# Start of the kernel: the key/value weights move into one weight slot, the first query weight unit is prefetched into the other, and its high/low split is done in halves

A Trainium2 kernel in raw Bass, reviewed for correctness before it was run.

## The reference

~~~python
import jax, jax.numpy as jnp
from jax import lax
import numpy as np
D_MODEL = 1024
BATCH = 1
SEQ = 512
DEPTH = 2
CHUNK = 64
N_MIXERS = 2
EPS = 1e-6
A_HEADS = 16
A_HEAD_DIM = 64
A_KV_HEADS = 2
A_GROUP = A_HEADS // A_KV_HEADS
A_WINDOW = 128
A_WINDOW_CHUNKS = A_WINDOW // CHUNK
ROPE_THETA = 500000.0
ROPE_DIM = A_HEAD_DIM // 4
A_Q_COLS = A_HEADS * A_HEAD_DIM
A_KV_COLS = A_KV_HEADS * A_HEAD_DIM
A_IN_COLS = A_Q_COLS + 2 * A_KV_COLS
R_HEADS = 4
R_QK_DIM = D_MODEL // R_HEADS
R_V_DIM = 2 * D_MODEL // R_HEADS
R_ROT_BASE = 10000.0
R_QK_COLS = R_HEADS * R_QK_DIM
R_V_COLS = R_HEADS * R_V_DIM
R_IN_COLS = 2 * R_QK_COLS + 2 * R_V_COLS
D_FF = 2816
CONV_WIDTH = 3
N_A_LAYERS = (DEPTH + 1) // 2
N_B_LAYERS = DEPTH // 2
kernel_name = "hybrid_swa_sink_retention_convffn"
def rmsnorm(x, g):
    xf = x.astype(jnp.float32)
    y = xf * lax.rsqrt(jnp.mean(xf * xf, axis=-1, keepdims=True) + EPS)
    return (y * g.astype(jnp.float32)).astype(x.dtype)
def rotary(x, pos, base, rot_dim):
    half = rot_dim // 2
    inv_freq = base ** (-jnp.arange(half, dtype=jnp.float32) * 2.0 / rot_dim)
    ang = pos[:, None] * inv_freq[None, :]
    cos = jnp.cos(ang)[:, None, :].astype(x.dtype)
    sin = jnp.sin(ang)[:, None, :].astype(x.dtype)
    x1 = x[..., :half]
    x2 = x[..., half:rot_dim]
    return jnp.concatenate([x1 * cos - x2 * sin, x2 * cos + x1 * sin, x[..., rot_dim:]], axis=-1)
def swa_sink_attention(h, w_qkv, w_o, q_gain, k_gain, sinks):
    B, S, _ = h.shape
    nc = S // CHUNK
    qkv = h @ w_qkv
    q, k, v = jnp.split(qkv, [A_Q_COLS, A_Q_COLS + A_KV_COLS], axis=-1)
    q = q.reshape(B, S, A_HEADS, A_HEAD_DIM)
    k = k.reshape(B, S, A_KV_HEADS, A_HEAD_DIM)
    v = v.reshape(B, S, A_KV_HEADS, A_HEAD_DIM)
    q = rmsnorm(q, q_gain)
    k = rmsnorm(k, k_gain)
    pos = jnp.arange(S, dtype=jnp.float32)
    q = rotary(q, pos, ROPE_THETA, ROPE_DIM)
    k = rotary(k, pos, ROPE_THETA, ROPE_DIM)
    qb = q.reshape(B, nc, CHUNK, A_KV_HEADS, A_GROUP, A_HEAD_DIM)
    pad = A_WINDOW_CHUNKS - 1
    kp = jnp.pad(k.reshape(B, nc, CHUNK, A_KV_HEADS, A_HEAD_DIM), ((0, 0), (pad, 0), (0, 0), (0, 0), (0, 0)))
    vp = jnp.pad(v.reshape(B, nc, CHUNK, A_KV_HEADS, A_HEAD_DIM), ((0, 0), (pad, 0), (0, 0), (0, 0), (0, 0)))
    kb = jnp.concatenate([kp[:, j:j + nc] for j in range(A_WINDOW_CHUNKS)], axis=2)
    vb = jnp.concatenate([vp[:, j:j + nc] for j in range(A_WINDOW_CHUNKS)], axis=2)
    src_chunk = jnp.arange(nc)[:, None] - pad + jnp.arange(A_WINDOW_CHUNKS)[None, :]
    valid = jnp.repeat(src_chunk >= 0, CHUNK, axis=1)
    scores = jnp.einsum('bnqhgd,bnkhd->bnhgqk', qb, kb, preferred_element_type=jnp.float32)
    scores = scores * (A_HEAD_DIM ** -0.5)
    scores = jnp.where(valid[None, :, None, None, None, :], scores, jnp.float32(-1e30))
    sink = sinks.astype(jnp.float32).reshape(A_KV_HEADS, A_GROUP)[None, None, :, :, None, None]
    m = jnp.maximum(jnp.max(scores, axis=-1, keepdims=True), sink)
    p = jnp.exp(scores - m)
    probs = p / (jnp.sum(p, axis=-1, keepdims=True) + jnp.exp(sink - m))
    out = jnp.einsum('bnhgqk,bnkhd->bnqhgd', probs.astype(v.dtype), vb)
    return out.reshape(B, S, A_Q_COLS) @ w_o
def retention(h, w_in, w_o):
    B, S, _ = h.shape
    nc = S // CHUNK
    q, k, v, g = jnp.split(h @ w_in, [R_QK_COLS, 2 * R_QK_COLS, 2 * R_QK_COLS + R_V_COLS], axis=-1)
    q = q.reshape(B, S, R_HEADS, R_QK_DIM)
    k = k.reshape(B, S, R_HEADS, R_QK_DIM)
    v = v.reshape(B, S, R_HEADS, R_V_DIM)
    pos = jnp.arange(S, dtype=jnp.float32)
    q = rotary(q, pos, R_ROT_BASE, R_QK_DIM)
    k = rotary(k, pos, R_ROT_BASE, R_QK_DIM) * jnp.asarray(R_QK_DIM ** -0.5, dtype=k.dtype)
    dt = q.dtype
    log_gamma = jnp.log1p(-jnp.power(2.0, -5.0 - jnp.arange(R_HEADS, dtype=jnp.float32)))
    idx = jnp.arange(CHUNK, dtype=jnp.float32)
    intra = jnp.exp(log_gamma[:, None, None] * jnp.abs(idx[:, None] - idx[None, :])).astype(dt)
    q_dec = jnp.exp(log_gamma[:, None] * (idx + 1.0)).astype(dt)[None, :, :, None]
    k_dec = jnp.exp(log_gamma[:, None] * (CHUNK - 1.0 - idx)).astype(dt)[None, :, :, None]
    chunk_dec = jnp.exp(log_gamma * CHUNK).astype(dt)[None, :, None, None]
    def to_chunks(t):
        return t.reshape(B, nc, CHUNK, R_HEADS, t.shape[-1]).transpose(1, 0, 3, 2, 4)
    def step(state, inp):
        qi, ki, vi = inp
        s = jnp.einsum('bhqd,bhkd->bhqk', qi, ki) * intra
        o = jnp.einsum('bhqk,bhkv->bhqv', s, vi) + jnp.einsum('bhqd,bhdv->bhqv', qi, state) * q_dec
        state = state * chunk_dec + jnp.einsum('bhkd,bhkv->bhdv', ki * k_dec, vi)
        return state, o
    state0 = jnp.zeros((B, R_HEADS, R_QK_DIM, R_V_DIM), dt)
    _, o = lax.scan(step, state0, (to_chunks(q), to_chunks(k), to_chunks(v)))
    o = o.transpose(1, 0, 3, 2, 4).reshape(B, S, R_HEADS, R_V_DIM)
    of = o.astype(jnp.float32)
    o = (of * lax.rsqrt(jnp.mean(of * of, axis=-1, keepdims=True) + EPS)).astype(dt)
    return (jax.nn.silu(g) * o.reshape(B, S, R_V_COLS)) @ w_o
def conv_ffn(h, w_up, conv_w, conv_b, w_down):
    u = h @ w_up
    u = lax.conv_general_dilated(u, conv_w, window_strides=(1,), padding=[(CONV_WIDTH - 1, 0)],
                                 dimension_numbers=('NWC', 'WIO', 'NWC'),
                                 feature_group_count=2 * D_FF) + conv_b
    a, b = jnp.split(u, 2, axis=-1)
    return (jax.nn.gelu(a, approximate=False) * b) @ w_down
def setup_inputs(seed: int = 0) -> dict:
    key = jax.random.key(seed)
    ks = jax.random.split(key, 14)
    f32 = jnp.float32
    def w(k, shape, fan_in):
        return jax.random.normal(k, shape, f32) * (fan_in ** -0.5)
    return {
        "x": jax.random.normal(ks[0], (BATCH, SEQ, D_MODEL), f32),
        "norm1_g": 1.0 + 0.02 * jax.random.normal(ks[1], (DEPTH, D_MODEL), f32),
        "norm2_g": 1.0 + 0.02 * jax.random.normal(ks[2], (DEPTH, D_MODEL), f32),
        "attn_w_qkv": w(ks[3], (N_A_LAYERS, D_MODEL, A_IN_COLS), D_MODEL),
        "attn_w_o": w(ks[4], (N_A_LAYERS, A_Q_COLS, D_MODEL), A_Q_COLS),
        "attn_q_gain": 1.0 + 0.02 * jax.random.normal(ks[5], (N_A_LAYERS, A_HEAD_DIM), f32),
        "attn_k_gain": 1.0 + 0.02 * jax.random.normal(ks[6], (N_A_LAYERS, A_HEAD_DIM), f32),
        "attn_sinks": 0.5 * jax.random.normal(ks[7], (N_A_LAYERS, A_HEADS), f32),
        "ret_w_in": w(ks[8], (N_B_LAYERS, D_MODEL, R_IN_COLS), D_MODEL),
        "ret_w_o": w(ks[9], (N_B_LAYERS, R_V_COLS, D_MODEL), R_V_COLS),
        "ffn_w_up": w(ks[10], (DEPTH, D_MODEL, 2 * D_FF), D_MODEL),
        "ffn_conv_w": w(ks[11], (DEPTH, CONV_WIDTH, 1, 2 * D_FF), CONV_WIDTH),
        "ffn_conv_b": 0.01 * jax.random.normal(ks[12], (DEPTH, 2 * D_FF), f32),
        "ffn_w_down": w(ks[13], (DEPTH, D_FF, D_MODEL), D_FF),
    }
def reference(x, norm1_g, norm2_g, attn_w_qkv, attn_w_o, attn_q_gain, attn_k_gain, attn_sinks,
              ret_w_in, ret_w_o, ffn_w_up, ffn_conv_w, ffn_conv_b, ffn_w_down):
    for i in range(DEPTH):
        j = i // N_MIXERS
        h = rmsnorm(x, norm1_g[i])
        if i % N_MIXERS == 0:
            x = x + swa_sink_attention(h, attn_w_qkv[j], attn_w_o[j], attn_q_gain[j], attn_k_gain[j], attn_sinks[j])
        else:
            x = x + retention(h, ret_w_in[j], ret_w_o[j])
        h = rmsnorm(x, norm2_g[i])
        x = x + conv_ffn(h, ffn_w_up[i], ffn_conv_w[i], ffn_conv_b[i], ffn_w_down[i])
    return x
_drawn_inputs = setup_inputs
def setup_inputs(seed=0):
    import zlib
    import numpy as np
    out = dict(_drawn_inputs(seed))
    spreads = {}
    factors = {'attn_q_gain': 8.0,
     'attn_k_gain': 8.0,
     'attn_sinks': 8.0,
     'ffn_conv_b': 4.667,
     'norm2_g': 2.923}
    for name, (base, spread) in spreads.items():
        noise = np.random.default_rng([zlib.crc32(name.encode()), seed]).standard_normal(out[name].shape)
        drawn = base * np.exp(spread * noise) if base else spread * noise
        out[name] = __import__('jax').numpy.asarray(drawn.astype(out[name].dtype))
    for name, factor in factors.items():
        out[name] = (out[name] * factor).astype(out[name].dtype)
    return out
~~~

## The kernel before

This version passed the check below.

Parts that the change does not touch are left out, as marked.

~~~python
from contextlib import ExitStack
import numpy as np
import concourse.bass as bass
from concourse import mybir
F32 = mybir.dt.float32
F32R = mybir.dt.float32r
ALU = mybir.AluOpType
ACT = mybir.ActivationFunctionType
AX = mybir.AxisListType
P = 128
D = 1024
S = 512
KT = D // P
PT = S // P
EPS = 1e-6
CHUNK = 64
NCH = S // CHUNK
A_DH, A_KVH = 64, 2
A_ROT = A_DH // 4
A_SCALE = A_DH ** -0.5
ROPE_THETA = 500000.0
R_HEADS = 4
R_QK = D // R_HEADS
R_V = 2 * D // R_HEADS
R_BASE = 10000.0
RV_T = R_V // P
D_FF = 2816
FT = D_FF // P
KH = FT // 2
UW = 2048
DW = KH * P
KVC = 256
KV_ACT = 3
WARM_COLS = 256
WARM_MMS = 6
PAIR_KV = 0
PAIR_Q = 1
PAIR_WO = 3
PAIR_UP = (5, 40)
PAIR_DN = (5 + FT // 2, 40 + FT // 2)
PAIR_RET = PAIR_DN[0] + KT
assert PAIR_RET == 24 and PAIR_RET + 4 * R_HEADS == PAIR_UP[1]
C_DMAS = 6
NORM_A, NORM_F0, NORM_R, NORM_F1 = range(4)
SQ_BASE = (0, KT, 2 * KT, 3 * KT + R_HEADS * RV_T)
SQ_HEAD = 3 * KT
XE_WO, XE_DN0 = 0, KT
XE_RO = 2 * KT
XE_DN1 = 2 * KT + R_HEADS * KT
TD_QKV = 0
TD_WO = 9
TD_UP0 = TD_WO + 4
TD_RO = TD_UP0 + FT
TD_UP1 = TD_RO + 6 * R_HEADS
ST_A, ST_F0, ST_R, ST_HEAD, ST_F1 = 0, 1, 2, 3, 3 + R_HEADS
BC_F0, BC_R, BC_HEAD, BC_F1 = 0, 1, 2, 2 + R_HEADS
def trunk(nc, xT, w_kv, w_q, w_ao, w_up0, w_dn0, w_ret, w_up1, w_dn1, gains, conv, gain_col, gain_rot, sinks,
          ident_d, rot_a, rot_r, decay, out):
    ctx = ExitStack()
    with ctx:
        def sb(name, shape, dt=F32, scope=ctx):
            return scope.enter_context(nc.sbuf_tensor(name, shape, dt))
        def sem(name):
            return ctx.enter_context(nc.semaphore(name))
        x = sb("x", [P, KT, S])
        h_hi = sb("h_hi", [P, KT, S], F32R)
        h_lo = sb("h_lo", [P, KT, S], F32R)
        raw = sb("raw", [P, 2, UW])
        w_hi = sb("w_hi", [P, 2, UW], F32R)
        w_lo = sb("w_lo", [P, 2, UW], F32R)
        gain = sb("gain", [P, 4, KT])
        cvec = sb("cvec", [P, 2, FT, 8])
        ident = sb("ident", [P, P])
        ones = sb("ones", [P, 1])
        warm = sb("warm", [P, 1])
        mhalf = sb("mhalf", [P, 8])
        sq = sb("sq", [P, 2, S])
        ssum = sb("ssum", [P, S])
        var = sb("var", [P, 2, PT])
        rcol = sb("rcol", [P, 2, PT])
        rbc = sb("rbc", [P, 2, S])
        ps = ctx.enter_context(nc.psum_tensor("ps", [P, 8, S], F32))
        att = ExitStack()
        qn = sb("qn", [P, PT, D], scope=att)
        kd = sb("kd", [P, PT, A_KVH, 2, A_DH], scope=att)
        va = sb("va", [P, PT, A_KVH * A_DH], scope=att)
        ve = sb("ve", [P, PT, A_KVH * A_DH], scope=att)
        qT = sb("qT", [P, NCH, KT, CHUNK], scope=att)
        kTo = sb("kTo", [P, 2, A_KVH, PT, P], scope=att)
        kTe = sb("kTe", [P, 2, A_KVH, PT, P], scope=att)
        a_hi = sb("a_hi", [P, KT, S], F32R, scope=att)
        a_lo = sb("a_lo", [P, KT, S], F32R, scope=att)
        sqq = sb("sqq", [P, 2, S], scope=att)
        qvar = sb("qvar", [P, 2, 8], scope=att)
        qss = sb("qss", [P, 2, 8], scope=att)
        qs = sb("qs", [P, 2, 8], scope=att)
        gcol = sb("gcol", [P, 2], scope=att)
# ... lines 98 to 123 left out
        rt = sb("rt", [P, 4, S], scope=ret)
        qk_hi = sb("qk_hi", [P, 4, S], F32R, scope=ret)
        qk_lo = sb("qk_lo", [P, 4, S], F32R, scope=ret)
        v_hi = sb("v_hi", [P, PT, R_V], F32R, scope=ret)
        v_lo = sb("v_lo", [P, PT, R_V], F32R, scope=ret)
        pf = sb("pf", [P, 2, S], scope=ret)
        p_hi = sb("p_hi", [P, PT, S], F32R, scope=ret)
        p_lo = sb("p_lo", [P, PT, S], F32R, scope=ret)
        sg = sb("sg", [P, RV_T, S], scope=ret)
        o_hi = sb("o_hi", [P, RV_T, S], F32R, scope=ret)
        o_lo = sb("o_lo", [P, RV_T, S], F32R, scope=ret)
        csr = sb("csr", [P, 2, S], scope=ret)
        dec = sb("dec", [P, R_HEADS, S], scope=ret)
        tab = rt[:, 0:2, :]
        ret.close()
        x_in = [sem(f"x_in{k}") for k in range(KT)]
        g_in = sem("g_in")
        c_in = sem("c_in")
        r_in = sem("r_in")
        o_out = sem("o_out")
        warm_ok = sem("warm_ok")
        zero_ok, pe_warm = sem("zero_ok"), sem("pe_warm")
        kv_in = [sem(f"kv_in{k}") for k in range(KT)]
        kv_hi_ok, kv_lo_ok = sem("kv_hi_ok"), sem("kv_lo_ok")
        cst = sem("cst")
        w_loaded = [sem("w_loaded0"), sem("w_loaded1")]
        w_hi_ok, w_lo_ok, w_used = sem("w_hi_ok"), sem("w_lo_ok"), sem("w_used")
        tile_done = sem("tile_done")
        h_hi_ok, h_ready = sem("h_hi_ok"), sem("h_ready")
        sq_ok, ssum_ok = sem("sq_ok"), sem("ssum_ok")
        col_done, var_ok, r_ok, bc_done, bc_ok = (sem(n) for n in ("col_done", "var_ok", "r_ok", "bc_done", "bc_ok"))
        xe_ok = sem("xe_ok")
        v_ok, ve_ok = sem("v_ok"), sem("ve_ok")
        qsq_ok, qss_ok, qvar_ok, qs_ok, qn_ok, qrot_ok = (sem(n) for n in (
            "qsq_ok", "qss_ok", "qvar_ok", "qs_ok", "qn_ok", "qrot_ok"))
        pool_step = sem("pool_step")
        tp_done, tp_ok = sem("tp_done"), sem("tp_ok")
        s_done, mx_ok, nm_ok, dm_ok, ex_ok, den_ok, rd_ok, pn_ok = (sem(n) for n in (
            "s_done", "mx_ok", "nm_ok", "dm_ok", "ex_ok", "den_ok", "rd_ok", "pn_ok"))
        nsink_ok = sem("nsink_ok")
        pz_ok = sem("pz_ok")
        pt_done, pt_ok, pv_done, ahi_ok, alo_ok = (sem(n) for n in (
            "pt_done", "pt_ok", "pv_done", "ahi_ok", "alo_ok"))
        u_ok, yb_ok, y1_ok, y_ok, ge_ok, gp_ok, ghi_ok, glo_ok = (sem(n) for n in (
            "u_ok", "yb_ok", "y1_ok", "y_ok", "ge_ok", "gp_ok", "ghi_ok", "glo_ok"))
        csr_ok, rt_ok, rot_ok, qhi_ok, qlo_ok, vhi_ok, vlo_ok = (sem(n) for n in (
            "csr_ok", "rt_ok", "rot_ok", "qhi_ok", "qlo_ok", "vhi_ok", "vlo_ok"))
        rs_done, pf_ok, phi_ok, plo_ok, gx_ok, sg_ok = (sem(n) for n in (
            "rs_done", "pf_ok", "phi_ok", "plo_ok", "gx_ok", "sg_ok"))
        o_done, ot_ok, ohi_ok, olo_ok, pj_ok = (sem(n) for n in ("o_done", "ot_ok", "ohi_ok", "olo_ok", "pj_ok"))
        block = ctx.enter_context(nc.Block())
        def bank_of(n):
            return (n % PT) + (4 if 4 <= n < 8 else 0)
        def item_sums(eng, n):
            if n % PT < PT - 1:
                eng.wait_ge(tile_done, TD_QKV + 3 * (n // PT) + n % PT + 1)
            else:
                eng.wait_ge(w_used, 2 * (n // PT + 1))
        def score_bank(g):
            return (6, 7, 0)[g % 3]
        def turn_bank(g):
            return 3 - g if g < 2 else (4 + g % 4 if g < 6 else 3)
        def probs_bank(g):
            return 1 + g % 2
        GROUPS = [(g // NCH, g % NCH) for g in range(A_KVH * NCH)]
        def kv_cols(k):
            return k // 4, slice(k % 4 * KVC, (k % 4 + 1) * KVC)
        def kv_load(eng, k):
            if k < KT:
                s, cols = kv_cols(k)
                landed = w_loaded[s] if k % 4 == 3 else kv_in[k]
                eng.dma_start(raw[:, s, cols], w_kv[s][:, cols]).then_inc(landed, 16)
        def kv_wait(eng, part, unit_done, k):
            if k % 4 == 3:
                eng.wait_ge(unit_done, k // 4 + 1)
            else:
                eng.wait_ge(part, k - k // 4 + 1)
        @block.sync
        def _(sp):
            def load(src, pair, s, cols):
                sp.wait_ge(w_lo_ok, 2 * pair + s - 1)
                sp.dma_start(raw[:, s, 0:cols], src).then_inc(w_loaded[s], 16)
            for k in range(KT):
                sp.dma_start(x[:, k, :], xT[k]).then_inc(x_in[k], 16)
                if k == 0:
                    kv_load(sp, 0)
                if k + 1 >= KV_ACT:
                    kv_load(sp, k + 1)
            for cb in range(2):
                for s in range(2):
                    load(w_q[2 * cb + s], PAIR_Q + cb, s, UW)
            for j in range(2):
                for s in range(2):
                    load(w_ao[2 * j + s], PAIR_WO + j, s, UW)
            def rows(src, i):
                return src[bass.ds(i, 1), :, :].rearrange("o p f -> (o p) f")
            def mlp(layer, w_up, w_dn):
                with sp.Fori(0, FT // 2) as j:
                    for s in range(2):
                        load(rows(w_up, 2 * j + s), PAIR_UP[layer] + j, s, UW)
                with sp.Fori(0, KT) as j:
                    for s in range(2):
                        load(rows(w_dn, 2 * j + s), PAIR_DN[layer] + j, s, DW)
            mlp(0, w_up0, w_dn0)
            with sp.Fori(0, 4 * R_HEADS) as j:
                for s in range(2):
                    load(rows(w_ret, 2 * j + s), PAIR_RET + j, s, UW)
            mlp(1, w_up1, w_dn1)
            for m in range(KT):
                sp.wait_ge(xe_ok, XE_DN1 + m + 1)
                sp.dma_start(out[m], x[:, m, :]).then_inc(o_out, 16)
            sp.wait_ge(o_out, 16 * KT)
        @block.scalar
        def _(act):
            act.dma_start(gain[:, :, :], gains).then_inc(g_in, 16)
            for k in range(1, KV_ACT):
                kv_load(act, k)
            def split(pair, s, cols):
                act.wait_ge(w_loaded[s], 16 * (pair + 1))
                act.wait_ge(w_used, 2 * pair + s - 1)
                nc.scalar.activation(w_hi[:, s, 0:cols], raw[:, s, 0:cols], ACT.Copy).then_inc(w_hi_ok, 1)
            def hi_part(norm, m):
                nc.scalar.activation(h_hi[:, m, :], x[:, m, :], ACT.Copy,
                                     scale=gain[:, norm, m:m + 1]).then_inc(h_hi_ok, 1)
            def hi_tile(norm, m):
                hi_part(norm, m)
                square(SQ_BASE[norm], m, x[:, m, :])
            def square(base, m, src):
                n = base + m
                if not (isinstance(n, int) and n < 2):
                    act.wait_ge(ssum_ok, n - 1)
                nc.scalar.activation(sq[:, m % 2, :], src, ACT.Square).then_inc(sq_ok, 1)
            def broadcast_out(n, which, bank=7):
                act.wait_ge(bc_done, n + 1)
                nc.scalar.activation(rbc[:, which, :], ps[:, bank, :], ACT.Copy).then_inc(bc_ok, 1)
            act.wait_ge(warm_ok, 1)
            nc.scalar.activation(warm[:, :], warm[:, :], ACT.Copy)
            act.wait_ge(g_in, 16)
            for k in range(KT):
                s, cols = kv_cols(k)
                if k == 0:
                    act.wait_ge(x_in[k], 16)
                    hi_part(NORM_A, k)
                act.wait_ge(w_loaded[s] if k % 4 == 3 else kv_in[k], 16)
                nc.scalar.activation(w_hi[:, s, cols], raw[:, s, cols],
                                     ACT.Copy).then_inc(w_hi_ok if k % 4 == 3 else kv_hi_ok, 1)
                if k > 0:
                    act.wait_ge(x_in[k], 16)
                    hi_part(NORM_A, k)
            split(PAIR_Q, 0, UW)
            act.wait_ge(pe_warm, 1)
            for k in range(KT):
                square(SQ_BASE[NORM_A], k, x[:, k, :])
            split(PAIR_Q, 1, UW)
            def q_square(n, width):
                t = n % PT
                item_sums(act, n)
                if n >= 2:
                    act.wait_ge(qss_ok, n - 1)
                nc.scalar.activation(sqq[:, n % 2, 0:width], ps[:, bank_of(n), 0:width], ACT.Square,
                                     scale=rcol[:, 0, t:t + 1]).then_inc(qsq_ok, 1)
            def turned_out(g):
                act.wait_ge(tp_done, g + 1)
                b = ps[:, turn_bank(g), :]
                if g < 2:
                    own = b.rearrange("p (t c) -> p t c", c=P)
                    for par in range(2):
                        rows = slice(par * A_DH, (par + 1) * A_DH)
                        gk = gcol[rows, 1:2]
                        nc.scalar.activation(kTo[rows, par, g, :, :], own[rows], ACT.Copy, scale=gk)
                        nc.scalar.activation(kTe[rows, par, g, :, 0:CHUNK], own[rows, :, 0:CHUNK], ACT.Copy,
                                             scale=gk)
                        last = nc.scalar.activation(kTe[rows, par, g, 1:PT, CHUNK:P], own[rows, 0:PT - 1, CHUNK:P],
                                                    ACT.Copy, scale=gk)
                    last.then_inc(tp_ok, 1)
                else:
                    nc.scalar.activation(qT[:, :, g - 2, :], b.rearrange("p (n c) -> p n c", c=CHUNK),
                                         ACT.Copy, scale=gcol[:, 0:1]).then_inc(tp_ok, 1)
            act.wait_ge(r_ok, ST_A + 1)
            for t in range(PT):
                item_sums(act, t)
                nc.scalar.activation(va[:, t, :], ps[:, t, P:2 * P], ACT.Copy,
                                     scale=rcol[:, 0, t:t + 1]).then_inc(v_ok, 1)
                q_square(t, P)
            split(PAIR_Q + 1, 0, UW)
            act.wait_ge(c_in, 16 * C_DMAS)
            for n in range(4, 8):
                q_square(n, S)
                if n >= 6:
                    turned_out(n - 6)
            split(PAIR_Q + 1, 1, UW)
            def exps(g):
                _, n = GROUPS[g]
# ... lines 317 to 325 left out
            def probs_out(g):
                act.wait_ge(pt_done, g + 1)
                if g >= 2:
                    act.wait_ge(pv_done, g - 1)
                nc.scalar.activation(pT[:, g % 2, :], ps[:, probs_bank(g), :], ACT.Copy).then_inc(pt_ok, 1)
            split(PAIR_WO, 0, UW)
            q_square(8, S)
# ... lines 333 to 339 left out
            NG = len(GROUPS)
# ... lines 341 to 356 left out
            def mlp(layer, last_layer):
                up, dn = PAIR_UP[layer], PAIR_DN[layer]
                def up_pair(j, s, cols, first=False):
                    i = 2 * j + s
                    f = FT * layer + i
# ... lines 362 to 372 left out
                    nc.scalar.activation(g_hi[:, bass.ds(i, 1), :].rearrange("p o f -> p (o f)"), gp[:, :],
                                         ACT.Copy).then_inc(ghi_ok, 1)
                for s in range(2):
                    up_pair(0, s, UW, first=True)
# ... lines 377 to 379 left out
                for s in range(2):
                    up_pair(FT // 2 - 1, s, DW)
                def down(m, e, cols):
                    if cols:
                        split(dn + m + 1, 0, cols)
# ... lines 385 to 401 left out
            def qkvg(h, first):
# ... lines 403 to 409 left out
                rotated(h, 1)
                if not first:
                    for s in range(2):
                        split(p0 + 2, s, UW)
                split(pv + 1, 0, UW)
                act.wait_ge(w_used, 2 * pv + 2)
                for t in range(PT):
                    nc.scalar.activation(v_hi[:, t, :], ps[:, 4 + t, :], ACT.Copy,
                                         scale=rcol[:, 0, t:t + 1]).then_inc(vhi_ok, 1)
                split(pv + 1, 1, UW)
                for t in range(PT):
                    w = S - t * P
                    act.wait_ge(pf_ok, 4 * h + t + 1)
                    nc.scalar.activation(p_hi[:, t, 0:w], pf[:, t % 2, 0:w], ACT.Copy).then_inc(phi_ok, 1)
                for s in range(2):
                    for e in range(2):
# ... lines 426 to 430 left out
                for m in range(RV_T):
                    act.wait_ge(ot_ok, 4 * h + m + 1)
                    nc.scalar.activation(o_hi[:, m, :], sg[:, m, :], ACT.Copy).then_inc(ohi_ok, 1)
                    square(SQ_HEAD + 4 * h, m, ps[:, m, :])
                split(pv + 2, 1, UW)
            def rotated(h, s):
                for i in range(2):
                    act.wait_ge(rot_ok, 4 * h + 2 * s + i + 1)
                    nc.scalar.activation(qk_hi[:, 2 * s + i, :], rt[:, 2 * i, :], ACT.Copy).then_inc(qhi_ok, 1)
            act.wait_ge(w_used, 2 * PAIR_RET)
            act.dma_start(tab, rot_r).then_inc(r_in, 16)
# ... lines 442 to 444 left out
            with act.Fori(1, R_HEADS) as h:
                qkvg(h, False)
            broadcast_out(BC_HEAD + R_HEADS - 1, 1)
            for m in range(KT):
# ... lines 449 to 457 left out
        def _(dve):
            def split(pair, s, cols):
                dve.wait_ge(w_hi_ok, 2 * pair + s + 1)
                nc.vector.tensor_tensor(w_lo[:, s, 0:cols], raw[:, s, 0:cols], w_hi[:, s, 0:cols].bitcast(F32),
                                        ALU.subtract).then_inc(w_lo_ok, 1)
            def lo_tile(norm, m, xm, hm, lm, g):
                dve.wait_ge(h_hi_ok, KT * norm + m + 1)
                nc.vector.scalar_tensor_tensor(lm, xm, g, hm.bitcast(F32), ALU.mult,
                                               ALU.subtract).then_inc(h_ready, 1)
            def lo_static(norm, m):
                lo_tile(norm, m, x[:, m, :], h_hi[:, m, :], h_lo[:, m, :], gain[:, norm, m:m + 1])
            def variance(n, which, width, bank=6):
                dve.wait_ge(col_done, n + 1)
                nc.vector.tensor_scalar(var[:, which, :], ps[:, bank, 0:PT], 1.0 / width, EPS, ALU.mult,
                                        ALU.add).then_inc(var_ok, 1)
            def add_tile(m, bank):
                nc.vector.tensor_tensor(x[:, m, :], ps[:, bank, :], x[:, m, :], ALU.add).then_inc(xe_ok, 1)
            nc.vector.memset(warm[:, :], 0.0).then_inc(warm_ok, 1)
            nc.vector.memset(sq[:, 0, 0:WARM_COLS], 0.0).then_inc(zero_ok, 1)
            for k in range(KT):
                s, cols = kv_cols(k)
                if k == 0:
                    lo_static(NORM_A, k)
                kv_wait(dve, kv_hi_ok, w_hi_ok, k)
                nc.vector.tensor_tensor(w_lo[:, s, cols], raw[:, s, cols], w_hi[:, s, cols].bitcast(F32),
                                        ALU.subtract).then_inc(w_lo_ok if k % 4 == 3 else kv_lo_ok, 1)
                if k > 0:
                    lo_static(NORM_A, k)
            split(PAIR_Q, 0, UW)
            for m in range(1, KT):
                dve.wait_ge(sq_ok, SQ_BASE[NORM_A] + m + 1)
                if m == 1:
                    nc.vector.tensor_tensor(ssum[:, :], sq[:, 0, :], sq[:, 1, :], ALU.add).then_inc(ssum_ok, 2)
                else:
                    dve.wait_ge(ssum_ok, SQ_BASE[NORM_A] + m)
                    nc.vector.tensor_tensor(ssum[:, :], ssum[:, :], sq[:, m % 2, :], ALU.add).then_inc(ssum_ok, 1)
            variance(ST_A, 0, D, bank=7)
            split(PAIR_Q, 1, UW)
            def q_var(n, heads):
                dve.wait_ge(qsq_ok, n + 1)
                nc.vector.tensor_reduce(qss[:, n % 2, 0:heads],
                                        sqq[:, n % 2, 0:heads * A_DH].rearrange("p (h d) -> p h d", d=A_DH),
                                        AX.X, ALU.add).then_inc(qss_ok, 1)
                dve.wait_ge(qss_ok, n + 1)
                nc.vector.tensor_scalar(qvar[:, n % 2, 0:heads], qss[:, n % 2, 0:heads], 1.0 / A_DH, EPS,
                                        ALU.mult, ALU.add).then_inc(qvar_ok, 1)
            def q_norm(n, heads):
                t = n % PT
                src = ps[:, bank_of(n), 0:heads * A_DH].rearrange("p (h d) -> p h d", d=A_DH)
                if n < 4:
                    dst = kd[:, t, :, 0, :]
                else:
                    cb = (n - 4) // 4
                    dst = qn[:, t, cb * S:(cb + 1) * S].rearrange("p (h d) -> p h d", d=A_DH)
                dve.wait_ge(qs_ok, n + 1)
                nc.vector.scalar_tensor_tensor(dst, src, rcol[:, 0, t:t + 1],
                                               qs[:, n % 2, 0:heads].unsqueeze(2).to_broadcast([P, heads, A_DH]),
                                               ALU.mult, ALU.mult).then_inc(qn_ok, 1)
            def q_items(items, heads, pair, s, after):
                q_var(items[0], heads)
                for n in items:
# ... lines 519 to 521 left out
                    if n == after:
                        split(pair, s, UW)
            q_items(range(0, 4), 2, PAIR_Q + 1, 0, after=3)
            q_items(range(4, 8), 8, PAIR_Q + 1, 1, after=5)
            dve.wait_ge(c_in, 16 * C_DMAS)
            nc.vector.tensor_scalar(nsink[:, :, :], sink[:, :, :], -1.0, None, ALU.mult).then_inc(nsink_ok, 1)
# ... lines 528 to 547 left out
            def heads_out(g):
                c, n = GROUPS[g]
                src = ps[:, 4 + g % 2, 0:4 * CHUNK].rearrange("p (j q) -> p j q", q=CHUNK)
                dst = (slice(None), slice(4 * c, 4 * c + 4), slice(n * CHUNK, (n + 1) * CHUNK))
                dve.wait_ge(pv_done, g + 1)
                nc.vector.tensor_copy(a_hi[dst], src).then_inc(ahi_ok, 1)
                dve.wait_ge(ahi_ok, g + 1)
                nc.vector.tensor_tensor(a_lo[dst], src, a_hi[dst].bitcast(F32), ALU.subtract).then_inc(alo_ok, 1)
            split(PAIR_WO, 0, UW)
            q_var(8, 8)
# ... lines 558 to 568 left out
            NG = len(GROUPS)
# ... lines 570 to 594 left out
            def mlp(layer, last_layer):
                up, dn = PAIR_UP[layer], PAIR_DN[layer]
                td = (TD_UP0, TD_UP1)[layer]
                def up_pair(j, s, cols, first=False):
                    i = 2 * j + s
                    f = FT * layer + i
# ... lines 601 to 624 left out
                    nc.vector.tensor_tensor(g_lo[gi].rearrange("p o f -> p (o f)"), gp[:, :],
                                            g_hi[gi].rearrange("p o f -> p (o f)").bitcast(F32),
                                            ALU.subtract).then_inc(glo_ok, 1)
                for s in range(2):
                    up_pair(0, s, UW, first=True)
# ... lines 630 to 632 left out
                for s in range(2):
                    up_pair(FT // 2 - 1, s, DW)
                def down(m, e, cols):
                    if cols:
                        split(dn + m + 1, 0, cols)
# ... lines 638 to 651 left out
            mlp(0, False)
            def rotary(p, s, h, first=False):
                dve.wait_ge(w_used, 2 * p + s + 1)
                if first:
# ... lines 656 to 665 left out
            def rotated_lo(h, s):
                for i in range(2):
                    n = 2 * s + i
                    dve.wait_ge(qhi_ok, 4 * h + n + 1)
                    nc.vector.tensor_tensor(qk_lo[:, n, :], rt[:, 2 * i, :], qk_hi[:, n, :].bitcast(F32),
                                            ALU.subtract).then_inc(qlo_ok, 1)
            def qkvg(h, first):
                p0 = PAIR_RET if first else PAIR_RET + 4 * h - 1
# ... lines 674 to 687 left out
                for t in range(PT):
                    dve.wait_ge(vhi_ok, 4 * h + t + 1)
                    nc.vector.scalar_tensor_tensor(v_lo[:, t, :], ps[:, 4 + t, :], rcol[:, 0, t:t + 1],
                                                   v_hi[:, t, :].bitcast(F32), ALU.mult,
                                                   ALU.subtract).then_inc(vlo_ok, 1)
                split(pv + 1, 1, UW)
                def p_lo_part(t):
                    dve.wait_ge(phi_ok, 4 * h + t + 1)
                    nc.vector.tensor_tensor(p_lo[:, t, 0:S - t * P], pf[:, t % 2, 0:S - t * P],
                                            p_hi[:, t, 0:S - t * P].bitcast(F32), ALU.subtract).then_inc(plo_ok, 1)
                for t in range(PT):
                    if t >= 2:
# ... lines 700 to 715 left out
                def o_lo_part(m):
                    dve.wait_ge(ohi_ok, 4 * h + m + 1)
                    nc.vector.tensor_tensor(o_lo[:, m, :], sg[:, m, :], o_hi[:, m, :].bitcast(F32),
                                            ALU.subtract).then_inc(olo_ok, 1)
                for m in range(RV_T):
                    dve.wait_ge(o_done, 4 * h + m + 1)
# ... lines 722 to 754 left out
        def _(pool):
# ... lines 756 to 760 left out
            for dst, src in ((gcol[:, :], gain_col), (grot[:, :, :, :], gain_rot), (rota[:, :, :, :], rot_a),
                             (ident[:, :], ident_d),
                             (sink[:, :, :], sinks), (cvec[:, :, :, :], conv)):
                pool.dma_start(dst, src).then_inc(c_in, 16)
            nc.gpsimd.memset(ones[:, :], 1.0).then_inc(cst, 1)
            nc.gpsimd.memset(mhalf[:, :], -0.5).then_inc(cst, 1)
            pool.wait_ge(cst, 2)
            nc.gpsimd.memset(kTo[A_DH:P, 0, :, :, :], 0.0).then_inc(cst, 1)
# ... lines 769 to 903 left out
        def _(pe):
# ... lines 905 to 910 left out
            def hidden(k, c0=0, c1=S):
                return h_hi[:, k, c0:c1], h_lo[:, k, c0:c1]
            def unit(pair, s):
                pe.wait_ge(w_lo_ok, 2 * pair + s + 1)
            def columns(n, squares, bank=6):
                pe.wait_ge(ssum_ok, squares)
# ... lines 917 to 920 left out
            def broadcast(n, which, bank=7):
# ... lines 922 to 926 left out
                last.then_inc(bc_done, 1)
            pe.wait_ge(zero_ok, 1)
            for _ in range(WARM_MMS):
                last = nc.tensor.matmul(ps[:, 6, 0:WARM_COLS], sq[:, 0, 0:P], sq[:, 0, 0:WARM_COLS],
                                        start=True, stop=True)
            last.then_inc(pe_warm, 1)
            pe.wait_ge(cst, 1)
            for k in range(KT):
                s, cols = kv_cols(k)
                kv_wait(pe, kv_lo_ok, w_lo_ok, k)
                pe.wait_ge(h_ready, k + 1)
                for t in range(PT):
# ... lines 939 to 1033 left out
            NG = len(GROUPS)
# ... lines 1035 to 1058 left out
            def mlp(layer):
                up, dn = PAIR_UP[layer], PAIR_DN[layer]
                norm = (NORM_F0, NORM_F1)[layer]
                def up_pair(j, s, first=False):
                    f = FT * layer + 2 * j + s
                    unit(up + j, s)
# ... lines 1065 to 1086 left out
                xe = (XE_DN0, XE_DN1)[layer]
                def down(m, e, wait_g=False):
                    if not (isinstance(m, int) and m < 2):
                        pe.wait_ge(xe_ok, xe + m - 1)
# ... lines 1091 to 1105 left out
            def qkvg(h, first):
# ... lines 1107 to 1146 left out
                for t in range(PT):
                    if not first:
                        pe.wait_ge(pj_ok, KT * (h - 1) + 5 + t)
                    for d in range(2):
                        key, query = slice(t * P, (t + 1) * P), slice(t * P, S)
                        last = mm3(ps[:, t, 0:S - t * P], (qk_hi[:, 2 + d, key], qk_lo[:, 2 + d, key]),
                                   (qk_hi[:, d, query], qk_lo[:, d, query]), d == 0, d == 1)
# ... lines 1154 to 1164 left out
                for m in range(RV_T):
# ... lines 1166 to 1169 left out
                    last.then_inc(o_done, 1)
            def project(h, p, last_head=False):
                for s in range(2):
                    unit(p, s)
                    for e in range(4):
                        if last_head and s == 0 and e == 1:
                            pe.wait_ge(sq_ok, SQ_HEAD + 4 * (h + 1))
                            columns(ST_HEAD + h, SQ_HEAD + 4 * (h + 1), bank=3)
                        if not last_head and s == 0 and e == 2:
                            pe.wait_ge(bc_ok, BC_HEAD + h + 1)
                        if last_head and s == 0 and e == 2:
# ... lines 1181 to 1194 left out
            with pe.Fori(1, R_HEADS) as h:
                qkvg(h, False)
            project(R_HEADS - 1, PAIR_UP[1] - 1, last_head=True)
            mlp(1)
def _tables():
    def angles(base, rot, half):
        inv = (np.float64(np.float32(base)) ** (-np.arange(half) * 2.0 / rot)).astype(np.float32)
        return (np.arange(S, dtype=np.float32)[:, None] * inv[None, :]).astype(np.float64)
    half = A_ROT // 2
    a = angles(ROPE_THETA, A_ROT, half)
    cos, sin = np.cos(a), np.sin(a)
    rot_a = np.stack([np.concatenate([cos, cos], 1), np.concatenate([-sin, sin], 1)])
    rot_a = rot_a.reshape(2, PT, P, A_ROT).transpose(2, 0, 1, 3).astype(np.float32)
    b = angles(R_BASE, R_QK, R_QK // 2)
    rot_r = np.stack([np.cos(b).T, np.sin(b).T], 1).astype(np.float32)
    lg = np.log1p(-np.power(2.0, -5.0 - np.arange(R_HEADS)))
    key, query = np.arange(P)[:, None, None], np.arange(S)[None, None, :]
    decay = np.exp(lg[None, :, None] * np.abs(query - key)) * (query // CHUNK >= key // CHUNK) * R_QK ** -0.5
    return np.eye(P, dtype=np.float32), rot_a, rot_r, decay.astype(np.float32)
def kernel(x, norm1_g, norm2_g, attn_w_qkv, attn_w_o, attn_q_gain, attn_k_gain, attn_sinks,
           ret_w_in, ret_w_o, ffn_w_up, ffn_conv_w, ffn_conv_b, ffn_w_down):
    import concourse.bacc as bacc
    from concourse.bass_utils import run_bass_kernel_spmd
    A = np.asarray
    c = np.ascontiguousarray
    arrays = {}
    arrays["xT"] = c(A(x)[0].T.reshape(KT, P, S))
    def moving(w, cols):
        return w.reshape(2, 4, P, cols).transpose(0, 2, 1, 3).reshape(2, P, 4 * cols)
    def stationary(w, kt, per):
        n = w.shape[1] // P
        return w.reshape(kt, P, n // per, per, P).transpose(2, 1, 3, 0, 4).reshape(n // per, P, per * kt * P)
    wqkv = A(attn_w_qkv)[0]
    arrays["w_kv"] = c(moving(wqkv[:, D:], 256))
    arrays["w_q"] = c(np.concatenate([moving(wqkv[:, 0:S], S), moving(wqkv[:, S:D], S)]))
    arrays["w_ao"] = c(stationary(A(attn_w_o)[0], KT, 2))
    for layer in range(2):
        wu = A(ffn_w_up)[layer].reshape(KT, P, 2, FT, P)
        wu_arr = c(wu.transpose(3, 1, 2, 0, 4).reshape(FT, P, UW))
        wd = A(ffn_w_down)[layer].reshape(2, KH, P, KT, P)
        wd_arr = c(wd.transpose(3, 0, 2, 1, 4).reshape(2 * KT, P, DW))
        arrays[f"w_up{layer}"], arrays[f"w_dn{layer}"] = wu_arr, wd_arr
    wr, wo = A(ret_w_in)[0], A(ret_w_o)[0]
    units = []
    for h in range(R_HEADS + 1):
        if h < R_HEADS:
            units += [stationary(wr[:, i * D + h * R_QK:i * D + (h + 1) * R_QK], KT, 2) for i in range(2)]
        if h > 0:
            units.append(stationary(wo[(h - 1) * R_V:h * R_V], RV_T, 4))
        if h < R_HEADS:
            units.append(moving(wr[:, 2 * D + h * R_V:2 * D + (h + 1) * R_V], R_V))
            units.append(stationary(wr[:, 4 * D + h * R_V:4 * D + (h + 1) * R_V], KT, 2))
    arrays["w_ret"] = c(np.concatenate(units))
    arrays["gains"] = c(np.stack([A(norm1_g)[0], A(norm2_g)[0], A(norm1_g)[1], A(norm2_g)[1]])
                        .reshape(4, KT, P).transpose(2, 0, 1))
    cw = np.concatenate([A(ffn_conv_w)[:, :, 0, :], A(ffn_conv_b)[:, None, :]], 1)
    arrays["conv"] = c(cw.reshape(2, 4, 2, FT, P).transpose(4, 0, 3, 2, 1).reshape(P, 2, FT, 8))
    half = A_ROT // 2
    qk = [A(attn_q_gain)[0], A(attn_k_gain)[0]]
    one = np.ones(A_ROT, np.float32)
    arrays["gain_col"] = c(np.stack([np.concatenate([one, g[A_ROT:]] * 2) for g in qk], 1))
    g_rot = np.stack([np.stack([g[:A_ROT], np.concatenate([g[half:A_ROT], g[:half]])]) for g in qk])
    arrays["gain_rot"] = c(np.broadcast_to(g_rot[None], (P, 2, 2, A_ROT)))
    sk = A(attn_sinks)[0].reshape(A_KVH, 2, 2, 2)
    sk = sk.transpose(2, 0, 3, 1).reshape(2, 1, A_KVH, 4)
    arrays["sinks"] = c(np.broadcast_to(sk, (2, CHUNK, A_KVH, 4)).reshape(P, A_KVH, 4))
    arrays["ident"], arrays["rot_a"], arrays["rot_r"], arrays["decay"] = (c(t) for t in _tables())
    nc = bacc.Bacc("TRN2", target_bir_lowering=False, num_devices=1)
    args = [nc.dram_tensor(f"in_{n}", a.shape, F32, kind="ExternalInput").ap() for n, a in arrays.items()]
    out = nc.dram_tensor("out", (KT, P, S), F32, kind="ExternalOutput").ap()
    names = list(arrays)
    by = dict(zip(names, args))
    trunk(nc, by["xT"], by["w_kv"], by["w_q"], by["w_ao"], by["w_up0"], by["w_dn0"], by["w_ret"], by["w_up1"],
          by["w_dn1"], by["gains"], by["conv"], by["gain_col"], by["gain_rot"], by["sinks"], by["ident"],
          by["rot_a"], by["rot_r"], by["decay"], out)
    r = run_bass_kernel_spmd(nc, [{f"in_{n}": a for n, a in arrays.items()}], core_ids=[0])
    got = r.results[0]["out"]
    return np.ascontiguousarray(got.reshape(D, S).T).reshape(1, S, D)
~~~

## The change

The key/value weights fill only half of each of the two weight slots. Packing all eight k-tiles into slot 1 leaves slot 0 empty, so the first query unit can be loaded straight behind the inputs instead of waiting for the key/value split. ScalarE and VectorE then split that unit in two halves, so VectorE can form the low part of the first half while ScalarE is still rounding the second. The host lays `w_kv` out as one `[P, KT * KVC]` array to match.

~~~diff
--- before.py
+++ after.py
@@ -72,9 +72,9 @@
         cvec = sb("cvec", [P, 2, FT, 8])
         ident = sb("ident", [P, P])
         ones = sb("ones", [P, 1])
         warm = sb("warm", [P, 1])
-        mhalf = sb("mhalf", [P, 8])
+        mhalf = sb("mhalf", [P, 32])
         sq = sb("sq", [P, 2, S])
         ssum = sb("ssum", [P, S])
         var = sb("var", [P, 2, PT])
         rcol = sb("rcol", [P, 2, PT])
@@ -141,9 +141,9 @@
         c_in = sem("c_in")
         r_in = sem("r_in")
         o_out = sem("o_out")
         warm_ok = sem("warm_ok")
-        zero_ok, pe_warm = sem("zero_ok"), sem("pe_warm")
+        zero_ok, pe_warm, q_half_ok = sem("zero_ok"), sem("pe_warm"), sem("q_half_ok")
         kv_in = [sem(f"kv_in{k}") for k in range(KT)]
         kv_hi_ok, kv_lo_ok = sem("kv_hi_ok"), sem("kv_lo_ok")
         cst = sem("cst")
         w_loaded = [sem("w_loaded0"), sem("w_loaded1")]
@@ -186,23 +186,24 @@
         def probs_bank(g):
             return 1 + g % 2
         GROUPS = [(g // NCH, g % NCH) for g in range(A_KVH * NCH)]
         def kv_cols(k):
-            return k // 4, slice(k % 4 * KVC, (k % 4 + 1) * KVC)
+            return 1, slice(k * KVC, (k + 1) * KVC)
         def kv_load(eng, k):
             if k < KT:
                 s, cols = kv_cols(k)
-                landed = w_loaded[s] if k % 4 == 3 else kv_in[k]
-                eng.dma_start(raw[:, s, cols], w_kv[s][:, cols]).then_inc(landed, 16)
+                landed = w_loaded[k // 4] if k % 4 == 3 else kv_in[k]
+                eng.dma_start(raw[:, s, cols], w_kv[:, cols]).then_inc(landed, 16)
         def kv_wait(eng, part, unit_done, k):
             if k % 4 == 3:
                 eng.wait_ge(unit_done, k // 4 + 1)
             else:
                 eng.wait_ge(part, k - k // 4 + 1)
         @block.sync
         def _(sp):
-            def load(src, pair, s, cols):
-                sp.wait_ge(w_lo_ok, 2 * pair + s - 1)
+            def load(src, pair, s, cols, free=False):
+                if not free:
+                    sp.wait_ge(w_lo_ok, 2 * pair + s - 1)
                 sp.dma_start(raw[:, s, 0:cols], src).then_inc(w_loaded[s], 16)
             for k in range(KT):
                 sp.dma_start(x[:, k, :], xT[k]).then_inc(x_in[k], 16)
                 if k == 0:
@@ -210,9 +211,9 @@
                 if k + 1 >= KV_ACT:
                     kv_load(sp, k + 1)
             for cb in range(2):
                 for s in range(2):
-                    load(w_q[2 * cb + s], PAIR_Q + cb, s, UW)
+                    load(w_q[2 * cb + s], PAIR_Q + cb, s, UW, free=(cb == 0 and s == 0))
             for j in range(2):
                 for s in range(2):
                     load(w_ao[2 * j + s], PAIR_WO + j, s, UW)
             def rows(src, i):
@@ -263,15 +264,17 @@
                 s, cols = kv_cols(k)
                 if k == 0:
                     act.wait_ge(x_in[k], 16)
                     hi_part(NORM_A, k)
-                act.wait_ge(w_loaded[s] if k % 4 == 3 else kv_in[k], 16)
+                act.wait_ge(w_loaded[k // 4] if k % 4 == 3 else kv_in[k], 16)
                 nc.scalar.activation(w_hi[:, s, cols], raw[:, s, cols],
                                      ACT.Copy).then_inc(w_hi_ok if k % 4 == 3 else kv_hi_ok, 1)
                 if k > 0:
                     act.wait_ge(x_in[k], 16)
                     hi_part(NORM_A, k)
-            split(PAIR_Q, 0, UW)
+            act.wait_ge(w_loaded[0], 16 * (PAIR_Q + 1))
+            nc.scalar.activation(w_hi[:, 0, 0:UW // 2], raw[:, 0, 0:UW // 2], ACT.Copy).then_inc(q_half_ok, 1)
+            nc.scalar.activation(w_hi[:, 0, UW // 2:UW], raw[:, 0, UW // 2:UW], ACT.Copy).then_inc(w_hi_ok, 1)
             act.wait_ge(pe_warm, 1)
             for k in range(KT):
                 square(SQ_BASE[NORM_A], k, x[:, k, :])
             split(PAIR_Q, 1, UW)
@@ -482,9 +485,14 @@
                 nc.vector.tensor_tensor(w_lo[:, s, cols], raw[:, s, cols], w_hi[:, s, cols].bitcast(F32),
                                         ALU.subtract).then_inc(w_lo_ok if k % 4 == 3 else kv_lo_ok, 1)
                 if k > 0:
                     lo_static(NORM_A, k)
-            split(PAIR_Q, 0, UW)
+            dve.wait_ge(q_half_ok, 1)
+            nc.vector.tensor_tensor(w_lo[:, 0, 0:UW // 2], raw[:, 0, 0:UW // 2],
+                                    w_hi[:, 0, 0:UW // 2].bitcast(F32), ALU.subtract)
+            dve.wait_ge(w_hi_ok, 2 * PAIR_Q + 1)
+            nc.vector.tensor_tensor(w_lo[:, 0, UW // 2:UW], raw[:, 0, UW // 2:UW],
+                                    w_hi[:, 0, UW // 2:UW].bitcast(F32), ALU.subtract).then_inc(w_lo_ok, 1)
             for m in range(1, KT):
                 dve.wait_ge(sq_ok, SQ_BASE[NORM_A] + m + 1)
                 if m == 1:
                     nc.vector.tensor_tensor(ssum[:, :], sq[:, 0, :], sq[:, 1, :], ALU.add).then_inc(ssum_ok, 2)
@@ -1224,9 +1232,9 @@
     def stationary(w, kt, per):
         n = w.shape[1] // P
         return w.reshape(kt, P, n // per, per, P).transpose(2, 1, 3, 0, 4).reshape(n // per, P, per * kt * P)
     wqkv = A(attn_w_qkv)[0]
-    arrays["w_kv"] = c(moving(wqkv[:, D:], 256))
+    arrays["w_kv"] = c(moving(wqkv[:, D:], KVC).transpose(1, 0, 2).reshape(P, KT * KVC))
     arrays["w_q"] = c(np.concatenate([moving(wqkv[:, 0:S], S), moving(wqkv[:, S:D], S)]))
     arrays["w_ao"] = c(stationary(A(attn_w_o)[0], KT, 2))
     for layer in range(2):
         wu = A(ffn_w_up)[layer].reshape(KT, P, 2, FT, P)
~~~

## The check

The check is the build for the chip, then a run in the instruction-level simulator with its race detector on. The run must end, and the outputs must be finite and agree with the reference within bounds. The ways it can end:

A. it passes
B. a data race: two accesses to the same memory (SBUF, PSUM or DRAM) that nothing orders, a PSUM bank conflict among them
C. a semaphore race: a wait that different increments can meet, or an increment or clear that is not ordered with a wait and can change what the wait sees
D. deadlock or hang: instructions wait on each other for ever, whether the build finds the cycle, the simulator stops, or the run times out
E. NaN or inf turns up in an output or on the way
F. wrong values: finite, but they differ from the reference by more than the check allows
G. a read of memory that was never written or still holds another tile's data, or an access out of bounds
H. the build refuses the kernel: no space, an operand or instruction that the hardware rules do not allow, or a check of the builder such as low-precision accumulation
I. the chip stops the program with an error

## The review, before the run

**Semaphore of slot 0 (least trusted).**
- `kv_load` still signals `w_loaded[k // 4] if k % 4 == 3`, so k-tile 3 adds 16 to `w_loaded[0]`.
- The first query load also adds 16 to `w_loaded[0]`. With `free=(cb == 0 and s == 0)` it skips `sp.wait_ge(w_lo_ok, 2 * pair + s - 1)`.
- Before the change that wait was `w_lo_ok >= 1`. It came from VectorE's split of k-tile 3, which follows ScalarE's `wait_ge(w_loaded[0], 16)`. The second DMA therefore could not exist until the first had been observed.
- Now SP issues x0, kv0, x1, x2, kv3, x3, kv4, x4, kv5, x5, kv6, x6, kv7, x7 and then q0, with no wait anywhere. kv3 and q0 can be in flight together on one semaphore.
- At k = 3 ScalarE runs `act.wait_ge(w_loaded[k // 4] ..., 16)` and then reads `raw[:, 1, 768:1024]`. The value 16 can come from kv3, from q0, or from a mix such as 10 + 6.
- Nothing orders q0's increment after this wait. The Trainium skill's DMA page says completion is not FIFO per issuing engine, and that two in-flight DMAs sharing a semaphore can pass an intermediate wait early. Issue order on SP does not close this.
- The rest of the file avoids the pattern. `x_in` and `kv_in` have one semaphore per tile, and the visible `c_in` and `o_out` waits are only for full totals.
- The later wait, `16 * (PAIR_Q + 1)` = 32, needs both DMAs and is sound.

**Semaphore of slot 1.** kv7 gives 16. The next load (`PAIR_Q`, s = 1) waits for `w_lo_ok >= 2`, which follows ScalarE's wait for 16. Only one DMA is in flight, so this is safe.

**raw and split buffers.**
- Slot 0 of `raw`, `w_hi` and `w_lo` has no earlier user, so dropping `w_used >= 1` and `w_lo_ok >= 1` is safe as far as bytes go.
- Slot 1 of `raw` is reloaded after `w_lo_ok >= 2`. That comes from VectorE's k = 7 split, which follows all eight splits in order.
- `w_hi[:, 1]` is rewritten by `split(PAIR_Q, 1, UW)` after `w_used >= 2`, which stands for the end of the key/value matmuls.
- Slot 0 of `raw` is reloaded for pair 2 after `w_lo_ok >= 3`, behind both VectorE halves.

**Counts.**
- `w_hi_ok` reaches 1, 2 and 3 at k = 3, k = 7 and the second query half. VectorE's `2 * PAIR_Q + 1` = 3 matches.
- `w_lo_ok` takes the same steps, and TensorE's `unit` for pair 1, slot 0 also needs 3.
- The first VectorE half has no increment, but the second follows it on the same engine. That is the idiom of `turned_out`, where only the last instruction signals.
- `q_half_ok` has one increment and one wait.

**Deadlock.** Waits were removed, and the new ones point at earlier ScalarE work whose own wait is only for the two DMAs. No cycle appears.

**Layout.**
- `moving(..., KVC)` gives `[2, P, 1024]`. The transpose and reshape put k-tile k at column `(k // 4) * 1024 + (k % 4) * 256` = `256 * k`, which equals `kv_cols(k)`.
- The range ends at 2048 = `UW`. The visible DMA, ScalarE, VectorE and TensorE loops all take `s, cols` from `kv_cols`.

**Build and numerics.**
- `mhalf` grows from 8 to 32 columns, which is 96 bytes per partition. Its uses are not shown. A full-width use against eight columns, or an almost full SBUF, would be refused, but neither is indicated.
- The arithmetic is unchanged. Halving an elementwise split gives the same values.

The shared `w_loaded[0]` is the one suspicion that no line closes. The race detector should object to the wait for 16, even if the simulated timing lets kv3 land first.

A 19%, B 7%, C 67%, D 1%, E 1%, F 1%, G 1%, H 3%, I 0%.

Forecast: C.

## The result

The version failed with a semaphore race.

~~~text
SemaphoreRace: SP (I-66) increments semaphore 127:w_loaded0 from 16 to 32 and is not ordered after Activation (I-264)'s wait for it >= 16, which can be met by SP (I-56) (incremented it to 16) and also by this update: on hardware the wait may pass after either.
~~~

## The repair

A later version passed the same check. Against the failing version:

~~~diff
--- before.py
+++ after.py
@@ -185,40 +185,40 @@
             return 3 - g if g < 2 else (4 + g % 4 if g < 6 else 3)
         def probs_bank(g):
             return 1 + g % 2
         GROUPS = [(g // NCH, g % NCH) for g in range(A_KVH * NCH)]
         def kv_cols(k):
             return 1, slice(k * KVC, (k + 1) * KVC)
         def kv_load(eng, k):
             if k < KT:
                 s, cols = kv_cols(k)
-                landed = w_loaded[k // 4] if k % 4 == 3 else kv_in[k]
+                landed = w_loaded[1] if k == KT - 1 else kv_in[k]
                 eng.dma_start(raw[:, s, cols], w_kv[:, cols]).then_inc(landed, 16)
         def kv_wait(eng, part, unit_done, k):
             if k % 4 == 3:
                 eng.wait_ge(unit_done, k // 4 + 1)
             else:
                 eng.wait_ge(part, k - k // 4 + 1)
         @block.sync
         def _(sp):
-            def load(src, pair, s, cols, free=False):
-                if not free:
-                    sp.wait_ge(w_lo_ok, 2 * pair + s - 1)
+            def load(src, pair, s, cols):
+                sp.wait_ge(w_lo_ok, 2 * pair + s - 1)
                 sp.dma_start(raw[:, s, 0:cols], src).then_inc(w_loaded[s], 16)
             for k in range(KT):
                 sp.dma_start(x[:, k, :], xT[k]).then_inc(x_in[k], 16)
                 if k == 0:
                     kv_load(sp, 0)
                 if k + 1 >= KV_ACT:
                     kv_load(sp, k + 1)
-            for cb in range(2):
-                for s in range(2):
-                    load(w_q[2 * cb + s], PAIR_Q + cb, s, UW, free=(cb == 0 and s == 0))
+            sp.dma_start(raw[:, 0, :], w_q[0]).then_inc(w_loaded[0], 16 * (PAIR_Q + 1))
+            load(w_q[1], PAIR_Q, 1, UW)
+            for s in range(2):
+                load(w_q[2 + s], PAIR_Q + 1, s, UW)
             for j in range(2):
                 for s in range(2):
                     load(w_ao[2 * j + s], PAIR_WO + j, s, UW)
             def rows(src, i):
                 return src[bass.ds(i, 1), :, :].rearrange("o p f -> (o p) f")
             def mlp(layer, w_up, w_dn):
                 with sp.Fori(0, FT // 2) as j:
                     for s in range(2):
                         load(rows(w_up, 2 * j + s), PAIR_UP[layer] + j, s, UW)
@@ -259,19 +259,19 @@
                 nc.scalar.activation(rbc[:, which, :], ps[:, bank, :], ACT.Copy).then_inc(bc_ok, 1)
             act.wait_ge(warm_ok, 1)
             nc.scalar.activation(warm[:, :], warm[:, :], ACT.Copy)
             act.wait_ge(g_in, 16)
             for k in range(KT):
                 s, cols = kv_cols(k)
                 if k == 0:
                     act.wait_ge(x_in[k], 16)
                     hi_part(NORM_A, k)
-                act.wait_ge(w_loaded[k // 4] if k % 4 == 3 else kv_in[k], 16)
+                act.wait_ge(w_loaded[1] if k == KT - 1 else kv_in[k], 16)
                 nc.scalar.activation(w_hi[:, s, cols], raw[:, s, cols],
                                      ACT.Copy).then_inc(w_hi_ok if k % 4 == 3 else kv_hi_ok, 1)
                 if k > 0:
                     act.wait_ge(x_in[k], 16)
                     hi_part(NORM_A, k)
             act.wait_ge(w_loaded[0], 16 * (PAIR_Q + 1))
             nc.scalar.activation(w_hi[:, 0, 0:UW // 2], raw[:, 0, 0:UW // 2], ACT.Copy).then_inc(q_half_ok, 1)
             nc.scalar.activation(w_hi[:, 0, UW // 2:UW], raw[:, 0, UW // 2:UW], ACT.Copy).then_inc(w_hi_ok, 1)
             act.wait_ge(pe_warm, 1)
~~~

## Which parts matter

Each of these was run through the same check:

- only the part of the repair at lines 194 to 194 (from `landed = w_loaded[k // 4] if k % 4 == 3 else kv_in[k]`) of the failing version: deadlocked ("DeadlockException: Deadlock detected! / simulate(): machine quiescent with 61 timeline(s) still parked — deadlock: /   core 0 I-1347: parked on SemWait { wait: SyncWait { sync_type: semaphore, id: 115, ant_name: Some("q_half_ok"), wait_mode: sem_ge_imm, wait_value: Some(1), wait_reg: None }, receive_overhead_ns: 7 }")
- only the part of the repair at lines 213 to 215 (from `for cb in range(2):`) of the failing version: failed with a semaphore race, as before
- only the part of the repair at lines 268 to 268 (from `act.wait_ge(w_loaded[k // 4] if k % 4 == 3 else kv_in[k], 16)`) of the failing version: deadlocked ("DeadlockException: Deadlock detected! / simulate(): machine quiescent with 38 timeline(s) still parked — deadlock: /   core 0 I-1327: parked on SemWait { wait: SyncWait { sync_type: semaphore, id: 129, ant_name: Some("w_hi_ok"), wait_mode: sem_ge_imm, wait_value: Some(1), wait_reg: None }, receive_overhead_ns: 7 }")
- the repair without its part at lines 194 to 194 (from `landed = w_loaded[k // 4] if k % 4 == 3 else kv_in[k]`) of the failing version: deadlocked ("DeadlockException: Deadlock detected! / simulate(): machine quiescent with 38 timeline(s) still parked — deadlock: /   core 0 I-1327: parked on SemWait { wait: SyncWait { sync_type: semaphore, id: 129, ant_name: Some("w_hi_ok"), wait_mode: sem_ge_imm, wait_value: Some(1), wait_reg: None }, receive_overhead_ns: 7 }")
- the repair without its part at lines 203 to 205 (from `def load(src, pair, s, cols, free=False):`) of the failing version: passed the check
- the repair without its part at lines 268 to 268 (from `act.wait_ge(w_loaded[k // 4] if k % 4 == 3 else kv_in[k], 16)`) of the failing version: failed with a semaphore race ("SemaphoreRace: Activation (I-264) waits for semaphore $127 w_loaded0 >= 16, which can be met part-way through SP (I-66) (incremented it to 32): on hardware the wait may pass before all of it has landed.")

## Why

**The fault.** Three lines make it together. `kv_load` keeps `landed = w_loaded[k // 4] if k % 4 == 3 else kv_in[k]`, so k-tile 3 adds 16 to `w_loaded[0]`. The first query load, called with `free=(cb == 0 and s == 0)`, adds 16 to the same semaphore and skips `sp.wait_ge(w_lo_ok, 2 * pair + s - 1)`. ScalarE at k = 3 still waits for `w_loaded[0]` to reach 16.

From k-tile 3 onwards SP issues kv3, x3, kv4, x4, kv5, x5, kv6, x6, kv7, x7, q0. The query load stands ten places after kv3, which fits the distance from I-56 to I-66.

In the simulated run I-56 took the semaphore to 16 and I-66 took it to 32. Nothing makes I-66's update wait for ScalarE's I-264, so either could meet that wait. This is what the message says.

Before the change the skipped wait was `w_lo_ok >= 1`. VectorE gives that after splitting k-tile 3, which follows ScalarE's own wait, so the two loads were ordered.

**The repair.** Three parts work together:
- Line 194 sends k-tile 3 to `kv_in[3]`.
- Line 268 makes ScalarE wait there.
- Lines 213 to 215 let q0 add `16 * (PAIR_Q + 1)` = 32 to `w_loaded[0]`. This keeps the `16 * (pair + 1)` totals: 32 for pair 1 and 48 for pair 2.

Each early wait then has one DMA that can meet it. This cures the fault: the prefetch stays, and the shared count is gone.

**What the runs of parts decide.**
- Only 194: q0 adds 16. In ScalarE's code the wait for `w_loaded[0]` at 32 comes before the half split that signals `q_half_ok`. In VectorE's code the wait for `q_half_ok` comes before the query unit's `w_lo_ok`. In SP's code the next slot 0 load comes after a wait for `w_lo_ok >= 3`. So ScalarE waits for SP, SP for VectorE, and VectorE for ScalarE. I-1347, parked on `q_half_ok`, fits VectorE's place.
- Only 268, and the repair without 194: ScalarE's wait on `kv_in[3]` comes before its split of k-tile 3, which signals `w_hi_ok`. No DMA increments `kv_in[3]`, so ScalarE never gets past it. Whoever waits for `w_hi_ok >= 1`, as I-1327 does, waits for ever.
- Only 213 to 215: k-tile 3 still shares the semaphore, and the race stays.
- The repair without 268: the wait for 16 can be met part-way through q0's 32, another semaphore race.
- The repair without 203 to 205 passes. Removing the `free` parameter is tidying.

Leaving out only 213 to 215 was not run; the old loop would still pass `free=` to a `load` that no longer takes it. With the `free` parameter kept as well, by count `w_loaded[0]` would stop at 16 against a wait for 32, the same circle as with 194 alone.

**No part in it.** The repair leaves the packed `w_kv` layout, the wider `mhalf`, the half splits and `q_half_ok` as they were, and the result passes.

**Not settled.** Restoring the skipped SP wait instead should also order the two loads, at the price of the prefetch; this was not run. The runs do not show whether a simulated read ever took wrong bytes.

## On a chip

It could do harm: the Trainium skill's page "DMA: Bandwidth & Descriptors" says a DMA runs on up to 16 engines that finish independently and each add one to its semaphore, and reports stale reads on trn2 when two DMAs in flight shared a semaphore. Here ScalarE could round part of `raw[:, 1, 768:1024]` before k-tile 3 had landed, if some engine finished its share of q0 while another still owed kv3. Nine other SP loads lie between the two, so a large lag is needed; nothing shown tells how often that happens, and no chip run is shown.

## The review in hindsight

The review named both the cause and the letter. The deciding step was to list SP's issue order from kv3 to q0 "with no wait anywhere", and to ask what the dropped `w_lo_ok >= 1` had ordered besides bytes. It kept two questions apart: slot 0 of `raw` was free, so the wait was not needed for the buffer, but the same wait had also kept the two increments of `w_loaded[0]` in sequence. It then refused issue order on one engine as an ordering of completions. Its statement that the later wait for 32 is sound also holds, since that total needs both DMAs. The message agrees with its prediction down to the values 16 and 32.

## What to carry to other kernels

When a wait is removed because a buffer is free, check what else it ordered, above all two DMAs that increment one semaphore. Where two DMAs increment one semaphore, a wait for the first one's count cannot tell them apart if the second may start before the first has landed; issue order on one engine does not hold the second back. When a DMA moves to another semaphore, move its waiter and correct the totals in the same change, since moving only one side here ended in deadlock or another semaphore race.
